# A change to a kernel

A Trainium2 kernel in raw Bass. Each change is traced through the code before it is run; then its result is given, and at the end why.

## The inputs

From the reference program:

~~~python
D_MODEL = 1024
BATCH = 1
SEQ = 256
DEPTH = 2
HEAD_DIM = 64
ROPE_THETA = 500000.0
ROPE_FRAC = 4
EPS = 1e-6
Q_BLOCK = 128
A_WIDTH = D_MODEL // 2
A_GROUPS = 4
A_GDIM = A_WIDTH // A_GROUPS
A_CHUNK = 128
B_HEADS = 8
B_QK_DIM = 32
B_V_DIM = 2 * B_QK_DIM
B_WIDTH = B_HEADS * B_V_DIM
C_WIDTH = D_MODEL // 2
C_KERNEL = 31
D_HEADS = 8
D_KV_GROUPS = 2
D_WIDTH = D_HEADS * HEAD_DIM
CMP_BLOCK = 32
CMP_STRIDE = 16
CMP_HIDDEN = 2 * HEAD_DIM
SLC_BLOCK = 64
SLC_TOPK = 16
WINDOW = 512
MEM_TOKENS = 256
M_HEADS = 4
M_WIDTH = M_HEADS * HEAD_DIM
MIX_WIDTH = A_WIDTH + B_WIDTH + M_WIDTH
EVEN_SPLITS = (A_WIDTH, A_WIDTH, A_WIDTH,
               2 * B_HEADS * B_QK_DIM, 2 * B_HEADS * B_QK_DIM, B_WIDTH, B_WIDTH,
               M_WIDTH, M_WIDTH)
ODD_SPLITS = (C_WIDTH, C_WIDTH, C_WIDTH,
              D_WIDTH, 6 * D_KV_GROUPS * HEAD_DIM, 3 * D_HEADS, D_WIDTH,
              M_WIDTH, M_WIDTH)
EVEN_IN = sum(EVEN_SPLITS)
ODD_IN = sum(ODD_SPLITS)
DEPTH_2 = 1
def setup_inputs(seed=0):
    out = dict(first_inputs(seed))
    for name, value in second_inputs(seed + 1).items():
        if name != "x":
            out[name + "_2"] = value
    return out
def setup_inputs(seed=0):
    import zlib
    import numpy as np
    out = dict(_drawn_inputs(seed))
    spreads = {}
    factors = {'mem_norm': 8.0,
     'l0_a_vnorm': 5.371,
     'l0_b_qnorm': 3.176,
     'l0_b_knorm': 3.023,
     'l0_b_lk1': 3.407,
     'l0_b_lq2': 200.0,
     'l0_b_subln': 3.843,
     'l0_m_qnorm': 8.0,
     'l0_m_knorm': 8.0,
     'l1_c_conv_b': 4.896,
     'l1_c_norm': 3.642,
     'l1_d_qnorm': 8.0,
     'l1_d_knorm': 8.0,
     'l1_d_cmp_pos_k': 21.539,
     'l1_d_cmp_pos_v': 31.072,
     'l1_m_qnorm': 8.0,
     'l1_m_knorm': 8.0,
     'norm1_w_2': 4.024,
     'merge_gate_b_2': 8.0,
     'ret_gn_w_2': 21.809,
     'lru_conv_b_2': 20.762,
     'lru_b_r_2': 49.715,
     'lru_b_i_2': 41.483,
     'norm2_w_2': 13.13,
     'ffn_conv_b_2': 19.313,
     'norm_f_w_2': 22.813}
    for name, (base, spread) in spreads.items():
        noise = np.random.default_rng([zlib.crc32(name.encode()), seed]).standard_normal(out[name].shape)
        drawn = base * np.exp(spread * noise) if base else spread * noise
        out[name] = __import__('jax').numpy.asarray(drawn.astype(out[name].dtype))
    for name, factor in factors.items():
        out[name] = (out[name] * factor).astype(out[name].dtype)
    return out
~~~

## The kernel

This version passes the check below. Parts that the changes do not touch are left out, as marked.

~~~python
from contextlib import ExitStack
from itertools import chain
import numpy as np
import concourse.bass as bass
from concourse import mybir
F32 = mybir.dt.float32
F32R = mybir.dt.float32r
I32 = mybir.dt.int32
ALU = mybir.AluOpType
ACT = mybir.ActivationFunctionType
AX_X = mybir.AxisListType.X
P = 128
S = 256
T = S // P
D = 1024
KT = D // P
CH = 512
HC = CH // 2
HALF = KT * HC
# ... lines 20 to 22 left out
SPLIT_SLOTS = 3
LEAD = 2
# ... lines 25 to 35 left out
FIRST = [("ident", P), ("mem_norm", KT), ("l0_norm", KT)]
EARLY = FIRST + [("causal", 3 * P), ("tril_t", P), ("cos0", 2 * 4), ("sin0", 2 * 4),
# ... lines 38 to 40 left out
         ("l1_norm", KT), ("cos1", 2 * 8), ("sin1", 2 * 8), ("cos_cmp", 8), ("sin_cmp", 8),
         ("cmp_mask", 2 * 16), ("cmp_valid", 2), ("conv_w", 4 * 31), ("conv_b", 4), ("c_norm", 512),
         ("d_qnorm", 64), ("d_knorm", 64), ("cmp_pos", 32), ("cmp_w2", 128), ("inv_freq", 64), ("lru_lambda", KT)]
LATE = [("norm1", KT), ("decay", RET_HEADS * 3 * P), ("ret_gn", KT), ("merge_b", 2 * KT), ("lru_conv_w", KT * 4),
        ("lru_conv_b", KT), ("lru_b_r", KT), ("lru_b_i", KT), ("norm2", KT),
# ... lines 46 to 51 left out
    return out, at
def both_of(names):
    return [(n, h) for n in names for h in range(2)]
# ... lines 55 to 60 stand in the diff
YC_NORM_AT = {11: 0, 12: 1, 13: 2, 14: 3}
YC_GATE = 16
LOW_BESIDE_NORM = {"q": both_of(["m_qg0"]), "k": both_of(["b_v"]), "y_b": [("out0", 1)]}
BESIDE_NORM = {"dq": 3, "dk": 2, "mq1": 3, "kc": 4}
CONV_IN = [(n, half) for half in range(2) for n in ("c_b", "c_a")]
MIX_ORDER = ["gate_r0", "gate_r1", "gate_l0", "gate_l1", "lru_o0", "lru_o1", "ret_o0", "ret_o1"]
# ... lines 67 to 85 stand in the diff
def split_slot(j):
    return (split_turn(j) + 2) % SPLIT_SLOTS
def split_before(j):
    n = split_turn(j) - SPLIT_SLOTS
    return HALVES.index(SPLIT_HALVES[n]) if n >= 0 else None
def hi_count(q):
    return 2 * split_turn(q // 2) + q % 2 + 1
def whole_ahead(j):
    return max([i for i in range(j) if WHOLE_BLOCK[i] == WHOLE_BLOCK[j]], default=None)
LATE_WHOLE = both_of(["lru_w"])
# ... lines 96 to 102 stand in the diff
        self.full, self.free, self.names = full, free, names
        self.index = {n: i for i, n in enumerate(names)}
        self.after = {}
        assert len(self.index) == len(names)
    def slot(self, name):
        return self.index[name] % len(self.full)
    def claim(self, eng, name):
        turn = self.index[name] // len(self.full)
        if turn > 0:
            eng.wait_ge(self.free[self.slot(name)], turn)
    def arrived(self, eng, name):
        eng.wait_ge(self.full[self.slot(name)], self.index[name] // len(self.full) + 1)
    def read(self, eng, name):
        eng.wait_ge(self.free[self.slot(name)], self.index[name] // len(self.full) + 1)
# ... lines 117 to 121 left out
class Milestones:
    def __init__(self, sem, names):
        self.sem, self.names, self.done = sem, names, 0
    def mark(self, ins, name, eng):
        assert self.names[self.done] == name, (self.names[self.done], name)
        self.done += 1
        ins.then_inc(self.sem, 1)
        eng.wait_ge(self.sem, self.done)
    def wait(self, eng, name):
        eng.wait_ge(self.sem, self.names.index(name) + 1)
class Chain:
    def __init__(self, eng, sem):
        self.eng, self.sem, self.count = eng, sem, 0
# ... lines 135 to 138 left out
class Unit:
# ... lines 140 to 150 left out
    def seg(self, t):
        return slice(self.keys[0] * t, self.keys[0] * t + self.keys[t])
    def cols(self, t, kb):
        at = self.keys[0] * t + P * kb
        return slice(at, at + min(P, self.keys[t]))
UNITS0 = [Unit("mem", h) for h in range(4)] + [Unit("diff", h, m) for h in range(8) for m in range(2)]
UNITS1 = [Unit("mem", h) for h in range(4)] + [Unit(k, h + j) for h in range(0, 8, 2) for k in ("cmp", "slc", "win")
# ... lines 158 to 164 stand in the diff
def xpose_names():
    out = [f"mem{j}" for j in range(4)] + [f"x0_{j}" for j in range(4)]
    out += ["mk0", "q0", "q1", "k0", "k1", "mq0"]
# ... lines 168 to 173 left out
    out += ["ya1_0", "ya1_1", "ym1", "yb1_0", "yb1_1"]
    out += [f"x2_{j}" for j in range(4)] + ["rq0", "rq1", "rk0", "rk1"] + [("ret", h) for h in range(RET_HEADS)]
    out += [f"ret_y{j}" for j in range(4)] + [f"x3_{j}" for j in range(4)]
    return out
def proj_names():
    out = []
    out += both_of(["kv0", "b_q", "b_k", "m_qg0", "b_v"] + L0_FILL + ["out0", "kv1"]) + CONV_IN
    out += both_of(["d_q", "dkv1", "m_qg1", "dkv2", "c_g", "d_g", "out1", "x_lru0", "x_lru1", "r_q", "r_k", "y_lru0"])
    out += [("y_lru1", 0)]
    for b in range(4):
        out += [("lru_r", b), ("lru_i", b), BESIDE_LRU[b]]
    out += [("r_v1", 1)]
    for b in ["g_ret0", "g_ret1"] + MIX_ORDER + ["mix_out0", "mix_out1"]:
        out += both_of([b])
    for i in range(FFN_STEPS):
        out += both_of([f"up_g{i}", f"up_v{i}"])
    return out
def build(nc, early_d, late_d, positions_d, x_d, mem_d, blocks_d, out_d):
    e_at, e_width = offsets(EARLY)
    l_at, l_width = offsets(LATE)
    half_index = {h: i for i, h in enumerate(HALVES)}
    whole_index = {h: i for i, h in enumerate(WHOLE)}
    late_index = {h: i for i, h in enumerate(LATE_WHOLE)}
    half_done, whole_done, late_done = {}, {}, {}
    with ExitStack() as ctx:
        def sb(name, shape, dt=F32):
            return ctx.enter_context(nc.sbuf_tensor(name, shape, dt))
        def sem(name):
            return ctx.enter_context(nc.semaphore(name))
        x = sb("x", [P, T, D])
        h_rows = sb("h_rows", [P, T, D])
# ... lines 205 to 211 stand in the diff
        with ExitStack() as block_2:
            w_late = block_2.enter_context(nc.sbuf_tensor("w_late", [P, LATE_WHOLE_SLOTS, HALF], F32))
        y_t = (sb("y_hi", [P, KT, S], F32R), sb("y_lo", [P, KT, S], F32R))
# ... lines 215 to 225 left out
        half_bias = sb("half_bias", [P, 4 * KT])
        decay_coef = sb("decay_coef", [P, 2, KT])
        lam_exp_in = sb("lam_exp_in", [P, 2, KT])
# ... lines 229 to 280 left out
        loaded = {n: sem(f"{n}_loaded") for n in ("first", "early", "mem0", "mem1", "x", "positions", "late")}
        quarter_landed = [sem(f"quarter_landed{i}") for i in range(RAW_SLOTS)]
        late_landed = [sem(f"late_landed{i}") for i in range(LATE_WHOLE_SLOTS)]
        whole_landed = {b: sem(f"whole_landed{b}") for b in sorted(set(WHOLE_BLOCK))}
        w_hi_ready = sem("w_hi_ready")
        w_lo_ready = sem("w_lo_ready")
# ... lines 287 to 296 stand in the diff
        xpose = Ring([sem(f"xpose_full{i}") for i in range(3)], [sem(f"xpose_free{i}") for i in range(3)],
                     xpose_names())
        n_units = len(UNITS0) + len(UNITS1)
        score = Ring([sem(f"score_full{i}") for i in range(3)], [sem(f"score_free{i}") for i in range(3)],
                     list(range(len(UNITS0))) + [("out0", 2), ("out0", 3)] + list(range(len(UNITS0), n_units))
                     + [("out1", 2), ("out1", 3)] + list(range(n_units, n_units + RET_HEADS)))
# ... lines 303 to 305 left out
        normed = Milestones(sem("normed"), ["mem", "x0", "mk0", "q", "k", "mq0", "a_v", "y_m0", "y_a0", "y_b",
                                               "x1", "mk1", "dq", "dk", "mq1", "hid", "kc", "conv", "y_m1",
                                               "y_c", "y_d", "x2", "rq", "rk", "g_ret", "x3"])
        NORMS = [("mem0", 1), ("mem1", 1), ("x0", 2), ("mk0", 8), ("q", 32), ("k", 32), ("mq0", 8), ("a_v", 8),
                 ("y_b", 16), ("x1", 2), ("mk1", 8), ("dq", 16), ("dk", 8), ("mq1", 8), ("kc", 2), ("y_c", 2), ("x2", 2), ("gn", 8),
# ... lines 311 to 342 left out
        def low_parts(q):
            pool = HALVES[q // 2] in GPSIMD_LO
            ahead = sum((h in GPSIMD_LO) == pool for h in SPLIT_HALVES[:split_turn(q // 2)])
            return (w_lo_ready if pool else w_lo_vector), 2 * ahead + q % 2 + 1
        def raw_left(q):
            return half_done[q // 2] if HALVES[q // 2] in RAW_WHOLE else low_parts(q)
        def wait_half(eng, half):
# ... lines 350 to 355 left out
            elif half in RAW_WHOLE:
# ... lines 357 to 360 left out
        def split_part(w, q):
            return w[split_slot(q // 2)][:, q % 2 * QUARTER:(q % 2 + 1) * QUARTER]
        def half_view(half, cols=HC):
            if half in whole_index:
                parts = [first[:, WHOLE_BLOCK[whole_index[half]], :]]
            elif half in late_index:
                parts = [w_late[:, late_index[half] % LATE_WHOLE_SLOTS, :]]
            elif half in RAW_WHOLE:
                i = 2 * half_index[half] % RAW_SLOTS
                return [raw[:, i:i + 2, :].rearrange("p q (k n) -> p (q k) n", n=cols)]
            else:
                parts = [w[split_slot(half_index[half])][:, :] for w in (w_hi, w_lo)]
            return [w.rearrange("p (k n) -> p k n", n=cols) for w in parts]
        def block_left(eng, block):
            eng.wait_ge(*whole_done[max(j for j, b in enumerate(WHOLE_BLOCK) if b == block)])
# ... lines 376 to 382 stand in the diff
        def turned(eng, *names):
            for name in names:
                xpose.read(eng, name)
# ... lines 386 to 394 left out
        def _(pe):
            begun, begun_whole, begun_late = [0], [0], [0]
            level_held = [None]
            def begin(half):
# ... lines 399 to 404 left out
                else:
                    assert half_index[half] == begun[0]
                    begun[0] += 1
# ... lines 408 to 413 left out
                else:
                    half_done[half_index[half]] = (sem_, value)
# ... lines 416 to 422 stand in the diff
                ring.after[name] = level()
            def full_value(ring, name):
                return ring.full[ring.slot(name)], ring.index[name] // len(ring.full) + 1
# ... lines 426 to 433 left out
            def rows_piece(name, half, src, cols=HC):
                proj.claim(pe, (name, half))
                begin((name, half))
                w = half_view((name, half))
                for t in range(T):
                    for k in range(KT):
                        mm = products(psum[:, PROJ_BANK + proj.slot((name, half)), t * HC:t * HC + cols],
                                      src(k, t) if callable(src) else pick(src, slice(None), k, slice(t * P, (t + 1) * P)),
                                      pick(w, slice(None), k, slice(0, cols)), k == 0, k == KT - 1)
                        if t == T - 1 and k == KT - 1:
                            fill(proj, mm, (name, half))
                            ends((name, half), *full_value(proj, (name, half)))
                        if k % 2 == 1:
                            yield
            def features_piece(name, half, src):
# ... lines 449 to 451 left out
                for a in range(2):
                    for k in range(KT):
                        mm = products(psum[:, PROJ_BANK + proj.slot((name, half)), a * S:(a + 1) * S],
                                      pick(w, slice(None), k, slice(a * P, (a + 1) * P)),
                                      src(k) if callable(src) else pick(src, slice(None), k, slice(None)),
                                      k == 0, k == KT - 1)
                        if a == 1 and k == KT - 1:
# ... lines 459 to 462 left out
            def project(name, src, cols=(HC, HC)):
                for half in range(2):
                    for _ in rows_piece(name, half, src, cols[half]):
# ... lines 466 to 491 left out
            def out_rest(layer):
                half = (f"out{layer}_r", 0)
                level_held[0] = OUT[layer] + 2
# ... lines 495 to 497 left out
                for c in range(4):
# ... lines 499 to 501 left out
                    for t in range(T):
                        for k in range(2):
                            mm = products(psum[:, bank + ring.slot(use), t * HC:(t + 1) * HC],
                                          pick(ym_t, slice(None), k, slice(t * P, (t + 1) * P)),
                                          pick(w, slice(None), k, slice(c * HC, (c + 1) * HC)),
# ... lines 507 to 509 left out
            def out_project(layer, early_k, turn_others, n_early):
                late_k = [k for k in range(KT) if k not in early_k]
                def add(c, ks):
# ... lines 513 to 515 left out
                    for t in range(T):
                        for k in ks:
                            mm = products(psum[:, bank + ring.slot(use), t * HC:(t + 1) * HC],
                                          pick(h_t, slice(None), k, slice(t * P, (t + 1) * P)),
# ... lines 520 to 561 left out
            pe.wait_ge(loaded["first"], 16)
# ... lines 563 to 620 left out
            layer_units(0, UNITS0, 0, operands0, (s for name, half in FILL[0] for s in rows_piece(name, half, h_t)))
# ... lines 622 to 643 left out
            project("kv1", mem_t)
# ... lines 645 to 648 left out
            for name, half in CONV_IN:
                for _ in features_piece(name, half, h_whole):
# ... lines 651 to 653 left out
            project("d_q", h_whole)
            project("dkv1", h_whole)
            chunk_read(pe, "dkv1")
# ... lines 657 to 660 left out
            project("m_qg1", h_whole)
            normed.wait(pe, "dk")
            for j in range(2):
                turn_pair(f"dk{j}", lambda a, t: rows[:, t, 3072 + (2 * j + a) * P:3072 + (2 * j + a + 1) * P])
# ... lines 665 to 667 left out
            for half in range(2):
                begin(("cmp_w1", half))
                w1 = half_view(("cmp_w1", half), P)[0]
# ... lines 671 to 677 left out
            for half in range(2):
                ends(("cmp_w1", half), *full_value(xpose, "hid_v"))
            beside = chain(rows_piece("dkv2", 0, h_whole), rows_piece("dkv2", 1, h_whole, 24))
# ... lines 681 to 706 left out
                mm = nc.tensor.transpose(psum[:, XPOSE_BANK + xpose.slot("kc"), g * 16:(g + 1) * 16],
                                         kc_rows[0:16, g].rearrange("p a d -> p (a d)"), ident[0:16, 0:16])
            fill(xpose, mm, "kc")
# ... lines 710 to 715 stand in the diff
                    return (mq_t[r:r + 64, u.head // 2, :], mk_t[r:r + 64, 1, u.head // 2, :],
                            lambda kb: mkv[:, 1, kb, 256 + 64 * u.head:320 + 64 * u.head])
                if u.kind == "cmp":
# ... lines 719 to 723 left out
            def conv_turns(i):
                if i in TURN_AT:
                    t = TURN_AT[i]
                    normed.wait(pe, "conv")
                    xpose.claim(pe, f"yc{t}")
                    for f in range(4):
                        mm = nc.tensor.transpose(psum[:, XPOSE_BANK + xpose.slot(f"yc{t}"), f * P:(f + 1) * P],
# ... lines 731 to 737 stand in the diff
            normed.wait(pe, "y_m1")
            turn_pair("ym1", lambda a, t: rows[:, t, 1792 + a * P:1792 + (a + 1) * P])
            out_rest(1)
            turned(pe, "ya1_0", "ya1_1")
            out_project(1, range(0, 4), lambda: turn_last(2560, "y_d", ("yb1_0", "yb1_1")), 2)
            keep_clock(xpose, XPOSE_BANK, "x2_0", 8)
            normed.wait(pe, "x2")
            for j in range(4):
                turn_normed(f"x2_{j}", j)
            keep_clock(proj, PROJ_BANK, ("x_lru0", 0), 4)
            turned(pe, "x2_2", "x2_3")
            project_features("x_lru0", h_t)
            project_features("x_lru1", h_t)
            project("r_q", h_t)
            project("r_k", h_t)
            project_features("y_lru0", h_t)
            for _ in features_piece("y_lru1", 0, h_t):
# ... lines 755 to 763 left out
            for b in range(4):
                for c, name in enumerate("ri"):
# ... lines 766 to 768 left out
                    for j in range(2):
                        for k in range(2):
                            mm = products(bank[:, j * S:(j + 1) * S],
                                          pick(lru_w[c], slice(None), b, k, slice(j * P, (j + 1) * P)),
# ... lines 773 to 775 left out
                for _ in (features_piece if b == 0 else rows_piece)(*BESIDE_LRU[b], h_t):
# ... lines 777 to 793 left out
            def mix_first():
                use = ("mix_out0", 0)
                proj.claim(pe, use)
                for k in range(KT):
# ... lines 798 to 802 left out
                    for t in range(T):
                        mm = products(psum[:, PROJ_BANK + proj.slot(use), t * HC:(t + 1) * HC],
                                      pick(y_t, slice(None), k, slice(t * P, (t + 1) * P)),
                                      pick(w, slice(None), k, slice(None)), (k, t) == (0, 0), k == KT - 1,
# ... lines 807 to 812 left out
            for _ in rows_piece("r_v1", 1, h_t):
                pass
            for half in range(2):
                for _ in rows_piece("g_ret0", half, h_t):
                    pass
                if half == 0:
                    chunk_read(pe, "r_v0")
                    chunk_read(pe, "r_v1")
# ... lines 821 to 824 left out
            project("g_ret1", h_t)
            for name in MIX_ORDER[0:4]:
                project_features(name, h_t)
            normed.wait(pe, "g_ret")
            for j in range(4):
                turn_pair(f"ret_y{j}", lambda a, t: h_rows[:, t, (2 * j + a) * P:(2 * j + a + 1) * P])
            src_lo.wait(pe, "lru_y")
# ... lines 832 to 834 left out
            project_features("ret_o0", h_t)
            project_features("ret_o1", h_t)
            mix_first()
            for _ in rows_piece("mix_out0", 1, y_t):
# ... lines 839 to 846 left out
            def ffn_down_last():
                i = FFN_STEPS - 1
                weights = []
                for t in range(T):
                    for h in range(2):
# ... lines 852 to 855 left out
                        for k in range(2):
                            for half in range(2):
                                mm = products(psum[:, 4 + 2 * t + half, :],
                                              pick(y_t, slice(None), 4 * (i % 2) + 2 * h + k, slice(t * P, (t + 1) * P)),
                                              pick(weights[h], slice(None), k, slice(half * CH, (half + 1) * CH)),
                                              False, (h, k) == (1, 1))
                    mm.then_inc(down_done, 1)
            def ffn_down(i):
                for h in range(2):
# ... lines 865 to 867 left out
                    for k in range(2):
                        for t in range(T):
                            for half in range(2):
                                mm = products(psum[:, 4 + 2 * t + half, :],
                                              pick(y_t, slice(None), 4 * (i % 2) + 2 * h + k, slice(t * P, (t + 1) * P)),
                                              pick(w, slice(None), k, slice(half * CH, (half + 1) * CH)),
# ... lines 874 to 876 left out
            for i in range(FFN_STEPS):
                project_features(f"up_g{i}", h_t)
                project_features(f"up_v{i}", h_t)
# ... lines 880 to 883 left out
        def _(sp):
            first_width = sum(width for _, width in FIRST)
            for t in range(T):
                sp.dma_start(rows[:, t, 0:D], mem_d[t * P:(t + 1) * P, :]).then_inc(loaded[f"mem{t}"], 16)
            def load_whole(j):
                ahead, block = whole_ahead(j), WHOLE_BLOCK[j]
                if ahead is not None:
                    sp.wait_ge(*whole_done[ahead])
                if 2 <= block < MEM_BLOCK and 2 <= j and (ahead is None or ahead < 2):
                    last = max(i for i in range(OUT[1]) if HALVES[i] not in RAW_WHOLE and split_slot(i) == (block - 2) // 2)
                    sp.wait_ge(*half_done[last])
                for n in range(2):
                    sp.dma_start(first[:, block, n * QUARTER:(n + 1) * QUARTER],
                                 blocks_d[2 * j + n]).then_inc(whole_landed[block], 16)
            load_whole(0)
            sp.dma_start(x[:, :, :], x_d.rearrange("(t p) d -> p t d", p=P)).then_inc(loaded["x"], 16)
            load_whole(1)
            def load_late(j):
                if j >= LATE_WHOLE_SLOTS:
                    sp.wait_ge(*late_done[j - LATE_WHOLE_SLOTS])
                else:
                    sp.wait_ge(*half_done[half_index[(("kv1", 1), ("out1_r", 0))[j]]])
                for n in range(2):
                    sp.dma_start(w_late[:, j % LATE_WHOLE_SLOTS, n * QUARTER:(n + 1) * QUARTER],
                                 blocks_d[2 * (len(WHOLE) + len(HALVES) + j) + n]
                                 ).then_inc(late_landed[j % LATE_WHOLE_SLOTS], 16)
            late_at = {half_index[h]: js for h, js in LATE_BESIDE.items()}
            for q in range(2 * len(HALVES)):
                if q >= RAW_SLOTS:
                    sp.wait_ge(*raw_left(q - RAW_SLOTS))
                sp.dma_start(raw[:, q % RAW_SLOTS, :],
                             blocks_d[2 * len(WHOLE) + q]).then_inc(quarter_landed[q % RAW_SLOTS], 16)
                if q % 2 == 1:
                    for j in late_at.get(q // 2, ()):
                        load_late(j)
# ... lines 919 to 925 stand in the diff
                sp.wait_ge(out_ready, t + 1)
                sp.dma_start(out_d[t * P:(t + 1) * P, :], h_rows[:, t, :]).then_inc(stored, 16)
            sp.wait_ge(stored, 16 * T)
        @block_.scalar
        def _(act):
            link = Chain(act, act_chain)
            split = [0]
            def split_to(n):
                while split[0] < min(n, len(HALVES)):
                    j = split[0]
                    split[0] += 1
                    if HALVES[j] in RAW_WHOLE:
                        continue
                    if split_before(j) is not None:
                        act.wait_ge(*half_done[split_before(j)])
                    slot_left(act, j, 0)
                    for q in (2 * j, 2 * j + 1):
                        act.wait_ge(quarter_landed[q % RAW_SLOTS], 16 * (q // RAW_SLOTS + 1))
                        nc.scalar.activation(split_part(w_hi, q), raw[:, q % RAW_SLOTS, :],
                                             ACT.Copy).then_inc(w_hi_ready, 1)
            def arrive(ring, name):
                split_to(ring.after[name] + LEAD)
                ring.arrived(act, name)
            def settle(ring, name):
                split_to(ring.after[name] + LEAD)
# ... lines 951 to 955 left out
            def source_hi(name, dst, gain):
                arrive(xpose, name)
                bank = psum[:, XPOSE_BANK + xpose.slot(name), :]
                if isinstance(gain, float):
                    ins = nc.scalar.activation(dst, bank.rearrange("p (a s) -> p a s", a=2), ACT.Copy, scale=gain)
                else:
                    for a in range(2):
                        ins = nc.scalar.activation(dst[:, a, :], bank[:, a * S:(a + 1) * S], ACT.Copy,
                                                   scale=gain[:, a:a + 1])
                src_hi.mark(ins, name, act)
            def source(name, dst, gain):
                arrive(xpose, name)
                bank = psum[:, XPOSE_BANK + xpose.slot(name), :]
                if isinstance(gain, float):
                    ins = nc.scalar.activation(dst, bank.rearrange("p (a s) -> p a s", a=2), ACT.Copy, scale=gain)
                else:
                    for a in range(2):
                        ins = nc.scalar.activation(dst[:, a, :], bank[:, a * S:(a + 1) * S], ACT.Copy,
# ... lines 974 to 981 left out
            def upper(name, dst, src):
                src_full.wait(act, name)
                src_hi.mark(nc.scalar.activation(dst, src, ACT.Copy), name, act)
# ... lines 985 to 1000 left out
            def copy_chunk(name, dst, cols=(HC, HC)):
                for half in range(2):
                    arrive(proj, (name, half))
                    c = slice(half * HC, half * HC + cols[half])
                    proj.freed(nc.scalar.activation(
                        dst[:, :, c], bank_of((name, half)).rearrange("p (t n) -> p t n", t=T)[:, :, 0:cols[half]],
                        ACT.Copy), (name, half), act)
            def unit_exp(i, u):
                split_to(score.after[i] + LEAD - 1)
# ... lines 1010 to 1015 left out
                split_to(score.after[i] + LEAD)
            def unit_evac(i, u):
                arrive(xpose, ("unit", i))
                if i >= 2:
                    split_to(pv_after[i - 2] + LEAD)
# ... lines 1021 to 1023 left out
                nc.scalar.activation(probs_t[0:keys, i % 2, 0:n], psum[0:keys, XPOSE_BANK + xpose.slot(("unit", i)), 0:n],
                                     ACT.Copy).then_inc(probs_in, 1)
            first_width = sum(width for _, width in FIRST)
            act.dma_start(early[:, 0:first_width], early_d[:, 0:first_width]).then_inc(loaded["first"], 16)
# ... lines 1028 to 1031 left out
            act.wait_ge(loaded["first"], 16)
            even_sources("mem", mem_t[0], E("mem_norm"))
            act.wait_ge(loaded["x"], 16)
            square_sums("x0", x)
            def memory_rows(l, half):
# ... lines 1037 to 1039 left out
                for t in range(T):
                    ins = nc.scalar.activation(mkv[:, l, t, half * HC:(half + 1) * HC], bank_of(use)[:, t * HC:(t + 1) * HC],
                                               ACT.Copy, scale=mem_scale[:, t:t + 1])
                proj.freed(ins, use, act)
            split_to(2)
            memory_rows(0, 0)
            for j in range(3):
                source_hi(f"x0_{j}", h_t[0][:, 2 * j:2 * j + 2, :], E("l0_norm")[:, 2 * j:2 * j + 2])
            source_hi("x0_3", h_t[0][:, 6:8, :], E("l0_norm")[:, 6:8])
            memory_rows(0, 1)
            split_to(SPLIT_SLOTS)
# ... lines 1051 to 1067 left out
            def fill_half(layer, p, name, gelu):
                arrive(proj, name)
                p_tmp = (p + layer) % 2
                if p >= 2:
                    settle(proj, FILL[layer][p - 2])
# ... lines 1073 to 1082 left out
            def layer_units(layer, units, base, extra=lambda i: None):
                n = len(units)
                for i in range(n + 2):
                    if i < n:
                        unit_exp(base + i, units[i])
                        for p in pieces_at(i, layer):
                            gelu = layer == 0 and p < 4
                            fill_half(layer, p, FILL[layer][p], gelu)
# ... lines 1091 to 1096 left out
            split_to(OUT[0] + 3)
            source_hi("ym0", ym_t[0], 0.5)
            for j in range(2):
                source_hi(f"ya0_{j}", h_t[0][:, 2 * j:2 * j + 2, :], 0.25)
            split_to(OUT[0] + 4)
            for j in range(2):
                source_hi(f"yb0_{j}", h_t[0][:, 4 + 2 * j:6 + 2 * j, :], 0.5 * (1.0 - LAM_INIT))
            split_to(OUT[0] + 5)
# ... lines 1105 to 1112 left out
            even_sources("x1_", h_whole[0], E("l1_norm"))
            for half in range(2):
                arrive(proj, ("c_b", half))
# ... lines 1116 to 1121 stand in the diff
                source(f"dq{j}", q_t[:, 2 * j:2 * j + 2, :], -64 ** -0.5)
            copy_chunk("m_qg1", rows[:, :, 1536:2048])
# ... lines 1124 to 1142 stand in the diff
                    act.wait_ge(yc_tanh, 1)
            layer_units(1, UNITS1, len(UNITS0), gate_conv)
            for j in range(2):
                source_hi(f"ya1_{j}", h_t[0][:, 2 * j:2 * j + 2, :], 0.25)
            source_hi("ym1", ym_t[0], 0.5)
            split_to(OUT[1] + 3)
            act.dma_start(late, late_d).then_inc(loaded["late"], 16)
            split_to(OUT[1] + 4)
            for j in range(2):
                source_hi(f"yb1_{j}", h_t[0][:, 4 + 2 * j:6 + 2 * j, :], 0.5)
            split_to(OUT[1] + 5)
            for c in range(4):
                part_squares("x2", c)
                split_to(X2 + c)
            act.wait_ge(loaded["late"], 16)
            sources_hi("x2_", h_t, L("norm1"))
            def copy_features(name, c0, i0, func=ACT.Copy, halves=(0, 1)):
# ... lines 1160 to 1164 left out
            copy_features("x_lru0", 3072, 0)
            copy_features("x_lru1", 3072, 2)
            copy_chunk("r_q", rows[:, :, 0:512])
            copy_chunk("r_k", rows[:, :, 512:1024])
            copy_features("y_lru0", 2048, 0, ACT.Gelu_apprx_tanh)
            copy_features("y_lru1", 2048, 2, ACT.Gelu_apprx_tanh, halves=(0,))
            def copy_values(n):
                use = (f"r_v{n // 2}", n % 2)
                arrive(proj, use)
                proj.freed(nc.scalar.activation(rows[:, :, 1024 + HC * n:1024 + HC * (n + 1)], by_tokens(bank_of(use)),
                                                ACT.Copy), use, act)
            act.wait_ge(lru_coef, 1)
            for b in range(4):
                for c, name in enumerate("ri"):
# ... lines 1179 to 1182 left out
                    for j in range(2):
                        f = 2 * b + j
                        dst = tile_of(3072, f) if name == "r" else act_tmp[:, b % 2, j * S:(j + 1) * S]
                        ins = nc.scalar.activation(dst, psum[:, PROJ_BANK + proj.slot(use), j * S:(j + 1) * S],
                                                   ACT.Tanh, scale=0.5, bias=half_bias[:, c * KT + f:c * KT + f + 1])
# ... lines 1188 to 1196 left out
                if b == 0:
                    copy_features("y_lru1", 2048, 2, halves=(1,))
# ... lines 1199 to 1215 left out
            src_full.wait(act, "lru_y")
            for h in range(RET_HEADS):
                if h == 2:
                    gate_tanh(0, 1)
                    split_to(proj.after[("g_ret0", 1)] + LEAD + 1)
# ... lines 1221 to 1226 left out
            upper("lru_y", y_t[0][:, :, :].rearrange("p (t k) s -> p t (k s)", t=T), rows[:, :, 3072:4096])
            for half in range(2):
                gate_tanh(1, half)
            for name in MIX_ORDER[0:4]:
                c, b = int(name[5] == "l"), int(name[6])
                if name == "gate_l0":
                    split_to(proj.after[("gate_r1", 1)] + LEAD + 1)
# ... lines 1234 to 1272 left out
        def _(vec):
# ... lines 1274 to 1276 left out
            def split_to(n):
                while split[0] < min(n, len(HALVES)):
                    half = HALVES[split[0]]
                    split[0] += 1
                    if half in SPLIT_HALVES and half not in GPSIMD_LO and half not in LO_BY_NAME:
                        own_low_parts(half)
# ... lines 1283 to 1295 left out
            def source_lo(name, pair, k, gain):
                arrive(xpose, name)
                src_hi.wait(vec, name)
# ... lines 1299 to 1319 left out
            def lower(name, pair, at, src):
                src_hi.wait(vec, name)
                src_lo.mark(V.tensor_tensor(pair[1][at], src, pair[0][at].bitcast(F32), ALU.subtract), name, vec)
            def own_low_parts(half):
                slot_left(vec, half_index[half], 1)
                for q in (2 * half_index[half], 2 * half_index[half] + 1):
                    vec.wait_ge(w_hi_ready, hi_count(q))
                    V.tensor_tensor(split_part(w_lo, q), raw[:, q % RAW_SLOTS, :], split_part(w_hi, q).bitcast(F32),
                                    ALU.subtract).then_inc(w_lo_vector, 1)
# ... lines 1329 to 1418 left out
            vec.wait_ge(loaded["first"], 16)
# ... lines 1420 to 1597 left out
            for t in range(T):
                arrive(xpose, f"z{t}")
                for g in range(4):
                    c = slice(g * P, (g + 1) * P)
# ... lines 1602 to 1608 left out
            for j in range(2):
                source_lo(f"ya0_{j}", h_t, 2 * j, 0.25)
# ... lines 1611 to 1614 left out
            split_to(OUT[0] + 4)
            for j in range(2):
                source_lo(f"yb0_{j}", h_t, 4 + 2 * j, 0.5 * (1.0 - LAM_INIT))
            split_to(OUT[0] + 5)
            recurrence_rate()
            def residual(layer):
                for c in range(4):
# ... lines 1622 to 1627 left out
                    if layer == 1:
                        x_ready.mark(V.memset(lam_tmp[:, 7:8], 0.0), f"x2_{c}", vec)
                        split_to(X2 + min(c, LEAD))
# ... lines 1631 to 1635 left out
            odd_sources("x1_", h_whole[0], E("l1_norm"))
# ... lines 1637 to 1647 left out
            chunk_settled("d_q")
# ... lines 1649 to 1652 left out
            chunk_settled("dkv1")
# ... lines 1654 to 1662 left out
            dk = heads(rows, 768, 4, 64)
            link(grouped_norm("dk", dk, E("d_knorm")))
            link(rope(dk, E("cos1"), E("sin1"), 8))
            for t in range(T):
                pair = rows[:, t, 3072:3584].rearrange("p (g c d) -> p g c d", c=2, d=64)
                for c in range(2):
                    ins = V.tensor_copy(pair[:, :, c, :], dk[:, t])
                    if (t, c) != (1, 1):
                        link(ins)
            normed.mark(ins, "dk", vec)
            taps(6)
            chunk_settled("m_qg1")
# ... lines 1675 to 1689 left out
                                      psum[:, XPOSE_BANK + xpose.slot("hid_t"), 0:4 * N_CMP]), "hid_t", vec)
            arrive(xpose, "kvc")
            xpose.freed(V.tensor_scalar(kvc[0:N_CMP].rearrange("p a b c -> p (a b c)"),
# ... lines 1693 to 1698 stand in the diff
            normed.mark(V.tensor_copy(kc_rows[0:N_CMP, :, 1, :], kc[:, 0]), "kc", vec)
            chunk_settled("dkv2")
            vec.wait_ge(gates_tanh, 1)
# ... lines 1702 to 1707 left out
            def piece1(p):
                name, half = FILL[1][p]
                at = 2048 if name == "c_g" else 2560
# ... lines 1711 to 1743 left out
            def place1(u):
                if u.kind == "mem":
                    return rows[:, :, 1536:1792], None, True
                kind = ("cmp", "slc", "win").index(u.kind)
                return rows[:, :, 3072:3584], gates[:, :, 3 * u.head + kind], kind == 0
            layer_units(1, UNITS1, len(UNITS0), place1, piece1, extra1)
            for j in range(2):
                source_lo(f"ya1_{j}", h_t, 2 * j, 0.25)
            source_lo("ym1", ym_t, 0, 0.5)
            normed.mark(V.tensor_tensor(rows[:, :, 2560:3072], rows[:, :, 2560:3072], rows[:, :, 3072:3584], ALU.mult),
                        "y_d", vec)
            split_to(OUT[1] + 4)
            for j in range(2):
                source_lo(f"yb1_{j}", h_t, 4 + 2 * j, 0.5)
# ... lines 1758 to 1760 left out
            sources_lo("x2_", h_t, L("norm1"))
            for n, name in enumerate(("lru_b_r", "lru_b_i")):
                link(V.tensor_scalar(half_bias[:, n * KT:(n + 1) * KT], L(name), 0.5, None, ALU.mult))
            link(V.tensor_scalar(half_bias[:, 2 * KT:], L("merge_b"), 0.5, None, ALU.mult))
# ... lines 1765 to 1789 left out
            for b in range(4):
                split_to(proj.after[("lru_i", b)] + LEAD)
# ... lines 1792 to 1864 left out
            src_hi.wait(vec, "lru_y")
            for t in range(T):
                at = (slice(None), slice(4 * t, 4 * t + 4), slice(None))
                ins = V.tensor_tensor(y_t[1][at], rows[:, t, 3072:4096].rearrange("p (k s) -> p k s", k=4),
                                      y_t[0][at].bitcast(F32), ALU.subtract)
            src_lo.mark(ins, "lru_y", vec)
            sources_lo("ret_y", h_t, L("ret_gn"))
            for name, c0 in (("lru_o", 2048), ("ret_o", 1024)):
                for b in range(2):
                    for half in range(2):
# ... lines 1875 to 1879 left out
                        if name == "ret_o":
                            src_full.mark(V.tensor_tensor(part, part, pair_of(2048, i), ALU.add), f"mix{i}", vec)
                            lower(f"mix{i}", y_t, (slice(None), slice(2 * i, 2 * i + 2), slice(None)),
# ... lines 1883 to 1892 left out
            sources_lo("x3_", h_t, L("norm2"))
            for i in range(FFN_STEPS):
# ... lines 1895 to 1913 left out
                for half in range(2):
# ... lines 1915 to 1925 left out
                    lower(name, y_t, (slice(None), slice(k, k + 2), slice(None)),
                          hidden.rearrange("p (k s) -> p k s", k=2))
            split_to(len(HALVES))
# ... lines 1929 to 1940 left out
        def _(pool):
            link = Chain(pool, pool_chain)
            split = [0]
            def split_to(n):
                while split[0] < min(n, len(HALVES)):
                    j = split[0]
                    split[0] += 1
                    if HALVES[j] not in GPSIMD_LO:
                        continue
                    for q in (2 * j, 2 * j + 1):
                        pool.wait_ge(w_hi_ready, hi_count(q))
                        slot_left(pool, j, 1)
                        lo, full, hi = split_part(w_lo, q), raw[:, q % RAW_SLOTS, :], split_part(w_hi, q)
                        for c in range(0, QUARTER, LO_COLS):
                            at = slice(c, c + LO_COLS)
                            ins = nc.gpsimd.tensor_tensor(lo[:, at], full[:, at], hi[:, at].bitcast(F32), ALU.subtract)
                        ins.then_inc(w_lo_ready, 1)
            link(nc.gpsimd.memset(minus_half[:, :], -0.5))
            for n, (name, width) in enumerate(NORMS):
                split_to(norm_level[name])
# ... lines 1961 to 1966 stand in the diff
    cols = lambda v: np.ascontiguousarray(v.reshape(-1, P).T)
    bc = lambda v: np.broadcast_to(v.reshape(1, -1), (P, v.size))
# ... lines 1969 to 2031 left out
    blocks = {"kv0": f["l0_m_wkv"], "kv1": f["l1_m_wkv"], "a_u": w0[:, 0:512], "a_v": w0[:, 512:1024],
# ... lines 2033 to 2036 left out
    blocks.update({
        "c_a": w1[:, 0:512], "c_b": w1[:, 512:1024], "c_g": w1[:, 1024:1536], "d_q": w1[:, 1536:2048],
        "dkv1": np.concatenate([kv(j) for j in (0, 2, 1, 3, 4, 5, 8, 9)], 1),
        "dkv2": np.concatenate([kv(j) for j in (6, 7, 10, 11)] + [w1[:, 2816:2840]], 1),
        "d_g": w1[:, 2840:3352], "m_qg1": w1[:, 3352:3864]})
    cmp_w1 = np.concatenate([f["l1_d_cmp_w1_" + n].reshape(32, 64, P).transpose(1, 0, 2).reshape(64, -1)
                             for n in "kv"])
    w2 = f["w_in_2"][0]
    for n, at in (("r_q", 0), ("r_k", 512), ("r_v0", 1024), ("r_v1", 1536), ("g_ret0", 2048), ("g_ret1", 2560),
                  ("x_lru0", 3072), ("x_lru1", 3584), ("y_lru0", 4096), ("y_lru1", 4608), ("gate_r0", 5120),
# ... lines 2047 to 2057 left out
    ready = {"cmp_w1": cmp_w1, "lru_w": lru_w}
# ... lines 2059 to 2076 left out
~~~

## The check

Each version is built for the chip and then run in the instruction-level simulator with its race detector on. The run must end, and the outputs must be finite and agree with the reference within bounds. A version can fail by a data race, a semaphore race, a deadlock, NaN or inf, wrong values, a read of memory that it has not written, or a refusal by the build. The simulator fills memory that was never written with NaN and refuses most reads of bytes that still belong to an earlier tile. The race detector takes semaphore waits and drains, with what follows from them, as order. Queue order serves between TensorE's matmuls and transposes, except in the row-tile case below; on another engine it does not order a compute instruction's write after an earlier compute instruction's read, whatever the distance. It also counts as data races, when nothing orders them, two engines on one PSUM bank and 32-partition quadrant, reads included; two matmuls from different row tiles of one tiling mode into one bank and quadrant; and two Pool instructions in which different Q7 cores both read or both write the same 16 partitions, the cores being counted from each operand's start partition. A wait on an engine's compute instruction covers its earlier compute instructions. Most reads of SBUF or PSUM bytes last written under another tensor's name are refused, padding included.

## Change 1, to the kernel above

~~~diff
--- before.py
+++ after.py
@@ -55,6 +55,7 @@
 L0_FILL = ["a_v", "a_u", "a_g", "b_g"]
 FILL = [both_of(L0_FILL), both_of(["c_g", "d_g"])]
 FILL_UNITS = [20, 28]
+FILL_FROM = [0, 2]
 CONV_END = 5
 TURN_AT = {6: 0, 9: 1}
 AV_NORM_AT = {7: 0, 8: 1, 10: 2, 11: 3}
@@ -67,19 +68,20 @@
 def out_halves(layer):
     return [(f"out{layer}_r", 0)] + [(f"out{layer}", c) for c in range(4)]
 L0_SPLIT = both_of(["b_q", "b_k", "m_qg0", "b_v"] + L0_FILL)
-WHOLE = both_of(["kv0"]) + CONV_IN + both_of(["d_q", "dkv1", "m_qg1", "cmp_w1", "dkv2", "c_g", "d_g"])
+WHOLE = both_of(["kv0"]) + CONV_IN + both_of(["d_q", "dkv1", "m_qg1", "cmp_w1", "dkv2"])
 RAW_WHOLE = both_of(["kv1"])
-HALVES = (L0_SPLIT + out_halves(0) + RAW_WHOLE + out_halves(1) + both_of(["x_lru0", "x_lru1", "r_q", "r_k", "y_lru0", "y_lru1", "r_v0", "r_v1", "g_ret0", "g_ret1"]
+HALVES = (L0_SPLIT + out_halves(0) + RAW_WHOLE + both_of(["c_g", "d_g"]) + out_halves(1) + both_of(["x_lru0", "x_lru1", "r_q", "r_k", "y_lru0", "y_lru1", "r_v0", "r_v1", "g_ret0", "g_ret1"]
                  + MIX_ORDER + ["mix_out0", "mix_out1"])
           + both_of([f"{n}{i}" for i in range(FFN_STEPS) for n in ("up_g", "up_v")][0:2])
           + [h for i in range(1, FFN_STEPS) for h in both_of([f"up_g{i}", f"up_v{i}", f"down{i - 1}"])]
           + both_of([f"down{FFN_STEPS - 1}"]))
 MEM_BLOCK = 8
-WHOLE_RING = [6, 7, 2, 3, 4, 5]
+WHOLE_RING = [4, 5, 6, 7, 2, 3]
 WHOLE_BLOCK = [9, 5] + [WHOLE_RING[j % len(WHOLE_RING)] for j in range(len(WHOLE) - 2)]
 WHOLE_TURN = [WHOLE_BLOCK[:j].count(b) for j, b in enumerate(WHOLE_BLOCK)]
 OUT = [HALVES.index(out_halves(layer)[0]) for layer in range(2)]
 X2 = HALVES.index(("x_lru0", 0))
+FILL1 = HALVES.index(("c_g", 0))
 SPLIT_HALVES = [h for h in HALVES if h not in RAW_WHOLE]
 def split_turn(j):
     return SPLIT_HALVES.index(HALVES[j])
@@ -96,7 +98,7 @@
 LATE_WHOLE_SLOTS = 2
 BESIDE_LRU = [("y_lru1", 1), ("r_v0", 0), ("r_v0", 1), ("r_v1", 0)]
 LATE_BESIDE = {("r_q", 0): (0, 1)}
-GPSIMD_LO = both_of(L0_FILL) + [("out0_r", 0), ("out0", 0), ("out1_r", 0), ("out1", 0)]
+GPSIMD_LO = both_of(L0_FILL + ["c_g", "d_g"]) + [("out0_r", 0), ("out0", 0), ("out1_r", 0), ("out1", 0)]
 LO_BY_NAME = both_of(["b_q", "b_k", "m_qg0", "b_v"]) + [("out0", 1)]
 class Ring:
     def __init__(self, full, free, names):
@@ -158,7 +160,7 @@
                                                for j in range(2)]
 def fill_after(i, layer):
     total = len(FILL[layer]) * KT
-    return min(total, total * (i + 1) // FILL_UNITS[layer])
+    return min(total, total * max(0, i + 1 - FILL_FROM[layer]) // (FILL_UNITS[layer] - FILL_FROM[layer]))
 def pieces_at(i, layer):
     before = fill_after(i - 1, layer) // KT if i else 0
     return range(before, fill_after(i, layer) // KT)
@@ -205,7 +207,8 @@
         rows = sb("rows", [P, T, 4096])
         with ExitStack() as first_layers:
             first = first_layers.enter_context(nc.sbuf_tensor("first", [P, 10, HALF], F32))
-            h_whole, mem_t = ([first[:, b, :].rearrange("p (k s) -> p k s", k=KT)] for b in (0, MEM_BLOCK))
+            mem_t = [first[:, MEM_BLOCK, :].rearrange("p (k s) -> p k s", k=KT)]
+            h_whole = mem_t
         h_t = (sb("h_hi", [P, KT, S], F32R), sb("h_lo", [P, KT, S], F32R))
         w_parts = [sb(f"w_{n}{i}", [P, HALF], F32R) for i in range(SPLIT_SLOTS) for n in ("hi", "lo")]
         w_hi, w_lo = w_parts[0::2], w_parts[1::2]
@@ -287,10 +290,11 @@
         w_lo_vector = sem("w_lo_vector")
         MIXED = [f"mix{i}" for i in range(4)]
         SRC = ([f"x0_{j}" for j in range(4)] + ["ym0", "ya0_0", "ya0_1", "yb0_0", "yb0_1"]
-               + ["ya1_0", "ya1_1", "ym1", "yb1_0", "yb1_1"] + [f"x2_{j}" for j in range(4)] + ["lru_y"] + [f"ret_y{j}" for j in range(4)]
+               + ["h1", "ya1_0", "ya1_1", "ym1", "yb1_0", "yb1_1"] + [f"x2_{j}" for j in range(4)] + ["lru_y"] + [f"ret_y{j}" for j in range(4)]
                + MIXED + [f"x3_{j}" for j in range(4)] + [f"ffn{j}" for j in range(2 * FFN_STEPS)])
         src_full = Milestones(sem("src_full"), ["cmp", "xc", "lru_y"] + MIXED
                               + [f"ffn{j}" for j in range(2 * FFN_STEPS)])
+        h1_lo = sem("h1_lo")
         src_lo = Milestones(sem("src_lo"), ["lru_y"] + MIXED + [f"ffn{j}" for j in range(2 * FFN_STEPS)])
         src_hi = Milestones(sem("src_hi"), SRC)
         proj = Ring([sem(f"proj_full{i}") for i in range(2)], [sem(f"proj_free{i}") for i in range(2)], proj_names())
@@ -376,7 +380,7 @@
         def slot_left(eng, j, part):
             if j < SPLIT_SLOTS and WHOLE_BLOCK[1] == 2 + 2 * split_slot(j) + part:
                 eng.wait_ge(*whole_done[1])
-            if OUT[1] <= j < OUT[1] + SPLIT_SLOTS:
+            if FILL1 <= j < FILL1 + SPLIT_SLOTS:
                 block_left(eng, 2 + 2 * split_slot(j) + part)
         def out_ring(c):
             return (proj, PROJ_BANK) if c < 2 else (score, SCORE_BANK)
@@ -416,7 +420,7 @@
             def level():
                 if begun[0] == 0:
                     return -LEAD
-                n = begun[0] if begun[0] > OUT[1] else min(begun[0], OUT[1] - LEAD)
+                n = begun[0] if begun[0] > FILL1 else min(begun[0], FILL1 - LEAD)
                 return n if level_held[0] is None else min(n, level_held[0])
             def fill(ring, mm, name):
                 ring.filled(mm, name)
@@ -710,6 +714,7 @@
             turned(pe, "dq0", "dq1", "mk1", "dk0", "dk1", "kc", "mq1")
             chunk_read(pe, "kv1")
             chunk_read(pe, "dkv2")
+            pe.wait_ge(h1_lo, 1)
             def operands1(u):
                 r, g = 64 * (u.head % 2), u.head // 4
                 if u.kind == "mem":
@@ -731,7 +736,7 @@
                                                  conv_out[:, f, t * P:(t + 1) * P], ident)
                     fill(xpose, mm, f"yc{t}")
             layer_units(1, UNITS1, len(UNITS0), operands1,
-                        (s for name, half in FILL[1] for s in rows_piece(name, half, h_whole)), conv_turns)
+                        (s for name, half in FILL[1] for s in rows_piece(name, half, h_t)), conv_turns)
             normed.wait(pe, "y_c")
             for j in range(2):
                 turn_pair(f"ya1_{j}", lambda a, t: rows[:, t, 3584 + (2 * j + a) * P:3584 + (2 * j + a + 1) * P])
@@ -919,7 +924,7 @@
                 if q == 3:
                     sp.dma_start(early[:, first_width:], early_d[:, first_width:]).then_inc(loaded["early"], 16)
                     sp.dma_start(positions[:, :], positions_d).then_inc(loaded["positions"], 16)
-                if q == 2 * OUT[1] - 1:
+                if q == 2 * FILL1 - 1:
                     for j in range(2, len(WHOLE)):
                         load_whole(j)
             for t in range(T):
@@ -1116,6 +1121,10 @@
                 proj.freed(nc.scalar.activation(rows[:, half, 3584:4096], bank_of(("c_b", half)), ACT.Tanh, scale=0.5),
                            ("c_b", half), act)
             source("mk1", mk_t[:, 1], 1.0)
+            for n in range(2):
+                k = slice(n * KT // 2, (n + 1) * KT // 2)
+                ins = nc.scalar.activation(h_t[0][:, k, :], h_whole[0][:, k, :], ACT.Copy)
+            src_hi.mark(ins, "h1", act)
             copy_chunk("d_q", rows[:, :, 0:512])
             copy_chunk("dkv1", rows[:, :, 512:1024])
             for j in range(2):
@@ -1124,19 +1133,20 @@
             gate_m.mark(nc.scalar.activation(gate_tmp[:, :, :], rows[:, :, 1792:2048], ACT.Tanh, scale=0.5), 1, act)
             for j in range(2):
                 source(f"dk{j}", k_t[:, 2 * j:2 * j + 2, :], 1.0)
+            split_to(FILL1 + 1)
             for j, name in enumerate("kv"):
                 arrive(xpose, f"hid_{name}")
                 hid_tanh.mark(nc.scalar.activation(act_tmp[0:2 * N_CMP, j, 0:P],
                                                    psum[0:2 * N_CMP, XPOSE_BANK + xpose.slot(f"hid_{name}"), 0:P],
                                                    ACT.Tanh, scale=0.5), name, act)
+            split_to(FILL1 + 2)
             copy_chunk("dkv2", rows[:, :, 1024:1304], (HC, 24))
+            split_to(FILL1 + 3)
             nc.scalar.activation(gates[:, :, :], rows[:, :, 1280:1304], ACT.Tanh, scale=0.5).then_inc(gates_tanh, 1)
             act.wait_ge(gates_tanh, 1)
             settle(xpose, "hid_k")
             settle(xpose, "hid_v")
             def gate_conv(i):
-                if i in (20, 22):
-                    split_to(OUT[1] + 1 + (i - 20) // 2)
                 if i == YC_GATE:
                     act.wait_ge(yc_normed, 1)
                     nc.scalar.activation(yc_gate, rows[:, :, 3584:4096], ACT.Tanh, scale=0.5).then_inc(yc_tanh, 1)
@@ -1693,6 +1703,7 @@
                                         psum[0:N_CMP, XPOSE_BANK + xpose.slot("kvc"), 0:256], 0.5, None, ALU.mult),
                         "kvc", vec)
             kc = kvc[0:N_CMP, 0:1]
+            split_to(FILL1 + 1)
             link(grouped_norm("kc", kc, E("d_knorm", N_CMP)))
             link(rope(kc, E("cos_cmp", N_CMP), E("sin_cmp", N_CMP), 8))
             link(V.tensor_copy(kc_rows[0:N_CMP, :, 0, :], kc[:, 0]))
@@ -1961,6 +1972,12 @@
                 mean_ready.wait(pool, name)
                 rstd_ready.mark(nc.gpsimd.tensor_tensor(rstd[:, n % 2, 0:width], mean_sq[:, n % 2, 0:width],
                                                         minus_half[:, 0:width], ALU.pow), name, pool)
+                if name == "dk":
+                    src_hi.wait(pool, "h1")
+                    for k in range(KT):
+                        ins = nc.gpsimd.tensor_tensor(h_t[1][:, k, :], h_whole[0][:, k, :], h_t[0][:, k, :].bitcast(F32),
+                                                      ALU.subtract)
+                    ins.then_inc(h1_lo, 1)
 def layout(inputs):
     f = {k: np.asarray(v) for k, v in inputs.items()}
     zeros = lambda n: np.zeros((P, n), np.float32)
~~~

### Trace

Step 1. The diff, hunk by hunk.
- `FILL_FROM = [0, 2]` delays the layer-1 fill pieces.
- `WHOLE` loses `c_g` and `d_g`. `HALVES` gains them between `RAW_WHOLE` and `out_halves(1)`. `WHOLE_RING` is rotated to `[4, 5, 6, 7, 2, 3]`, and `FILL1` is new.
- `GPSIMD_LO` gains `c_g` and `d_g`.
- `fill_after` uses `FILL_FROM`.
- `h_whole` moves from block 0 of `first` to block 8, shared with `mem_t`.
- `SRC` gains `"h1"`; semaphore `h1_lo` is new.
- `slot_left` and `level` go from `OUT[1]` to `FILL1`.
- PE waits on `h1_lo`, and the fill reads `h_t` instead of `h_whole`.
- SP starts the later whole loads at `q == 2 * FILL1 - 1`.
- ScalarE writes `h_t[0]` and marks `"h1"`; `split_to(FILL1 + 1..3)` come in, and the two splits in `gate_conv` go.
- VectorE gets `split_to(FILL1 + 1)` before the `kc` norm.
- Pool writes `h_t[1]` after the `"dk"` norm and increments `h1_lo`.

Step 2. Indices. `L0_SPLIT` is 8 names by 2, so 16 halves, 0 to 15. `out_halves(0)` gives 16 to 20, and `kv1` gives 21 and 22. `c_g` is 23 and 24, `d_g` is 25 and 26. So `FILL1` = 23 and `OUT[1]` = 27; before the change `OUT[1]` was 23. `SPLIT_HALVES` skips `kv1`, so the split turns of `c_g` and `d_g` are 21, 22, 23 and 24. `split_slot` is (turn + 2) % 3, which gives slots 2, 0, 1 and 2.

Step 3. Whole blocks. `WHOLE` now has 16 halves: `kv0` (0, 1), the convolution inputs (2 to 5), `d_q` (6, 7), `dkv1` (8, 9), `m_qg1` (10, 11), `cmp_w1` (12, 13), `dkv2` (14, 15). `WHOLE_BLOCK` is 9, 5, then 4, 5, 6, 7, 2, 3, 4, 5, 6, 7, 2, 3, 4, 5. No whole half uses block 8, so weights do not collide with the moved `h_whole`.

Step 4. Does `h_whole` in block 8 overwrite memory features still being read? The last printed reader of `mem_t` is `project("kv1", mem_t)`. ScalarE writes `h_whole` in `even_sources("x1_", ...)`, after `x1_` transposes on PE. The transposes' position against `kv1` is in left-out lines (645 to 648 or nearby), so this point cannot be fully closed here.

Step 5. Does `load_late(0)` overwrite `h_whole` too early? The `with` block of `first` ends before `h_t`, `w_parts` and `w_late` are allocated, so these lie over the blocks of `first`: `h_t` over 0 and 1, the split slots over 2 to 7, `w_late` over 8 and 9. The direct wait for j = 0 is still `("kv1", 1)`, which alone no longer covers the `dkv2` reads. The load is issued beside `("r_q", 0)`, half 36, after `raw_left` of an earlier half. The value of `RAW_SLOTS` is left out. For a ring of four quarters that half is 34, whose high part ScalarE writes only after `half_done[split_before(34)]`, half 31, `("out1", 3)`. PE runs that after `dkv2` and after its wait on `h1_lo`, which would cover the Pool and ScalarE reads too. For that ring size the chain orders the load.

Step 6. The new operands. ScalarE copies F32 SBUF to F32R SBUF, and Pool subtracts SBUF from SBUF. No PSUM is touched, so the GpSimd rule against PSUM is kept. Pool waits `src_hi.wait(pool, "h1")` before it reads `h_t[0]`. PE waits `h1_lo` ≥ 1, which one increment meets.

Step 7. The SP loads, traced at q = 45. `q == 2 * FILL1 - 1` is 45, so after the quarter-45 DMA SP runs `load_whole(2)`. There `whole_ahead(2)` searches blocks 9 and 5 for block 4 and finds none, so `ahead` is None. `block` is 4, the test `2 <= block < MEM_BLOCK and 2 <= j and (ahead is None or ahead < 2)` holds, and SP evaluates
`last = max(i for i in range(OUT[1]) if HALVES[i] not in RAW_WHOLE and split_slot(i) == (block - 2) // 2)`.
No hunk touches this line. `range(OUT[1])` is now 0 to 26 and takes in halves 23 to 26. The wanted slot is 1. Half 25, `("d_g", 0)`, has slot 1 by step 2, so `last` is 25. With the old list the range stopped at 22 and gave an `out0` half at the latest.

Step 8. Can `sp.wait_ge(*half_done[25])` ever be met? `half_done[25]` is the proj-ring full value of `("d_g", 0)`, recorded by `ends` in `rows_piece`; PE's code is built before SP's, so the entry exists and the build has no missing key. The increment is on the last matmul of that piece, inside layer 1's units.

Step 9. What must precede that matmul? ScalarE runs `split_to(FILL1 + 1)` before the `hid_` tanh. That handles half 23 and waits `quarter_landed[46 % RAW_SLOTS]` for quarter 46. Quarter 46 is issued by SP on the next trip of its q loop, behind `load_whole(2)`, where SP is held. So ScalarE cannot go past this call, and its later `copy_chunk("dkv2", ...)` never frees the `dkv2` slots of `proj`. That ring has two slots, so PE's claim for `("c_g", 0)` waits on the release of `("dkv2", 0)`, and `("d_g", 0)` lies two further on.

Step 10. Does another path fill `("d_g", 0)`? Its own weights are quarters 50 and 51, also behind the same SP wait. The convolution weights of `load_whole(2)` itself are not loaded either, and PE comes to `CONV_IN` before any fill piece. Each path returns to the held SP queue, so the cycle closes as SP, ScalarE, PE, SP, on every schedule.

Step 11. Remaining places. `slot_left` now guards halves 23 to 25 with `block_left`, whose last readers are `WHOLE` indices 12 to 15 and 10 to 11, done before those pieces are wanted. That hunk is consistent, but it is never exercised past the stop.

Step 12. Ranking. The points in steps 4 and 5 rest partly on unseen lines, and they are only possible. The wait in step 7 is certain: SP waits for the end of a half whose weights only SP itself can load later. The forecast is a deadlock, with SP stopped at `load_whole(2)` and the other engines stopping behind it.

Verdict before the run: it deadlocks (chance of passing: 3 in 100).

### Result

The version deadlocked.

~~~text
DeadlockException: Deadlock detected!
simulate(): machine quiescent with 42 timeline(s) still parked — deadlock:
  core 0 I-11043: parked on SemWait { wait: SyncWait { sync_type: semaphore, id: 147, ant_name: Some("mean_ready"), wait_mode: sem_ge_imm, wait_value: Some(12), wait_reg: None }, receive_overhead_ns: 35 }
  core 0 I-1577: parked on SemWait { wait: SyncWait { sync_type: semaphore, id: 115, ant_name: Some("whole_landed4"), wait_mode: sem_ge_imm, wait_value: Some(32), wait_reg: None }, receive_overhead_ns: 29 }
  core 0 I-6567: parked on SemWait { wait: SyncWait { sync_type: semaphore, id: 127, ant_name: Some("proj_full0"), wait_mode: sem_ge_imm, wait_value: Some(19), wait_reg: None }, receive_overhead_ns: 0 }
[cut]
~~~

## Trying a fix

Step 7 found this fault. The parked wait for `proj_full0` at 19 matches `half_done[25]`: `("d_g", 0)` is `proj` index 36, and 36 // 2 + 1 = 19. The wait for `whole_landed4` at 32 matches `("c_b", 0)`, whose load SP withholds. The search must end at `FILL1`.

~~~diff
--- before.py
+++ after.py
@@ -896,5 +896,5 @@
                     sp.wait_ge(*whole_done[ahead])
                 if 2 <= block < MEM_BLOCK and 2 <= j and (ahead is None or ahead < 2):
-                    last = max(i for i in range(OUT[1]) if HALVES[i] not in RAW_WHOLE and split_slot(i) == (block - 2) // 2)
+                    last = max(i for i in range(FILL1) if HALVES[i] not in RAW_WHOLE and split_slot(i) == (block - 2) // 2)
                     sp.wait_ge(*half_done[last])
                 for n in range(2):
~~~

With `range(FILL1)` the search picks halves 18, 19 and 20, all `out0` pieces that PE ends before the convolution, so SP can load the whole blocks. Halves 23 to 25 still wait for those blocks through `slot_left`, at calls placed after the last readers. The remaining risk is a second fault that the stop hid: Pool's left-out `norm_level` could ask too early for the low parts of `c_g`, or the `load_late` order of step 5 could fail. Both look sound. Chance of passing: 87 in 100.

The patched version passed the check.

The run confirms the one changed bound: the patched version passed, and it was not run on a chip. The patch cures the fault. It adds no order that the loads do not need, gives up no part of change 1, and the printed lines show no other place to mend. The try's worries about Pool's `norm_level` and the `load_late` order rest on left-out lines. The pass shows neither as a fault, for this check only.

## Why change 1 failed

The rule comes from the code: SP issues its DMAs in program order, so a wait there must not need data that SP loads later. Before change 1 the same line was safe because `OUT[1]` was itself 23, the point at which SP starts these loads. A chip would hang as well, by the code's own waits; not run.

The trace in hindsight. Step 7 decided it, and steps 8 to 10 hold and close the cycle. In step 9 the stop at `split_to(FILL1 + 1)` is sound but later than the real one: step 10 gives the earlier block, PE at `CONV_IN`. Steps 4 and 5 rested on left-out lines, step 5 also on an assumed ring of four quarters. The failing run stopped before step 5's load, which is issued beside half 36; step 4's place comes before `CONV_IN`, so the run had very likely passed it. The patched version leaves both places unchanged and passed, which settles them for this check only.

To carry over. When entries are inserted into an ordered list of weight halves, recompute every range bounded by an index into that list, and check that each wait on the loading queue can be met from what that queue has already issued: the loads of the half it names, and those of all work that must run before that half ends.
